# A change to a kernel

A Trainium2 kernel in raw Bass. Each change is traced through the code before it is run; then its result is given, and at the end why.

## The inputs

From the reference program:

~~~python
D_MODEL = 1024
BATCH = 1
SEQ = 512
DEPTH = 2
CHUNK = 64
N_META = 16
D_FF = 2816
N_BRANCH = 3
BRANCH_W = 512
RW_HEADS = 8
RW_HEAD = 64
RW_LORA_W = 64
RW_LORA_A = 64
RW_LORA_G = 128
RW_COLS = 3 * BRANCH_W + RW_LORA_W + RW_LORA_A + RW_LORA_G
RW_GN_EPS = 64e-5
ML_HEADS = 4
ML_HEAD = 128
ML_CONV = 4
ML_CHUNK = 64
ML_COLS = 4 * BRANCH_W + 2 * ML_HEADS
DSA_HEADS = 8
DSA_HEAD = 64
DSA_LATENT = 128
IDX_HEADS = 8
IDX_HEAD = 64
TOPK_MAX = 256
QBLOCK = 128
DSA_COLS = BRANCH_W + DSA_LATENT + IDX_HEADS * IDX_HEAD + IDX_HEAD + IDX_HEADS
GATE_COLS = N_BRANCH * D_MODEL
N_IN = RW_COLS + ML_COLS + DSA_COLS + GATE_COLS
NORM_EPS = 1e-6
kernel_name = "hybrid_rwkv7_mlstm_dsa_macaron_encoder"
_drawn_inputs = setup_inputs
def setup_inputs(seed: int = 0) -> dict:
    key = jax.random.key(seed)
    ks = iter(jax.random.split(key, 32))
    f32 = jnp.float32
    def nrm(shape, scale):
        return jax.random.normal(next(ks), shape, f32) * scale
    return {
        "x": nrm((BATCH, SEQ, D_MODEL), 1.0),
        "meta_tokens": nrm((N_META, D_MODEL), 1.0),
        "norm_gain": 1.0 + nrm((DEPTH, 6, D_MODEL), 0.02),
        "ffn_w_in": nrm((DEPTH, 2, D_MODEL, 2 * D_FF), D_MODEL ** -0.5),
        "ffn_w_out": nrm((DEPTH, 2, D_FF, D_MODEL), D_FF ** -0.5),
        "w_in": nrm((DEPTH, D_MODEL, N_IN), D_MODEL ** -0.5),
        "rw_mu": jax.random.uniform(next(ks), (DEPTH, RW_COLS), f32),
        "rw_w0": jnp.linspace(-6.5, -1.5, BRANCH_W, dtype=f32) + nrm((DEPTH, BRANCH_W), 0.1),
        "rw_w_up": nrm((DEPTH, RW_LORA_W, BRANCH_W), RW_LORA_W ** -0.5),
        "rw_a0": nrm((DEPTH, BRANCH_W), 0.1),
        "rw_a_up": nrm((DEPTH, RW_LORA_A, BRANCH_W), RW_LORA_A ** -0.5),
        "rw_g_up": nrm((DEPTH, RW_LORA_G, BRANCH_W), RW_LORA_G ** -0.5),
        "rw_k_k": 0.85 + nrm((DEPTH, BRANCH_W), 0.02),
        "rw_k_a": 1.0 + nrm((DEPTH, BRANCH_W), 0.02),
        "rw_r_k": nrm((DEPTH, RW_HEADS, RW_HEAD), 0.1),
        "rw_gn_gain": 1.0 + nrm((DEPTH, BRANCH_W), 0.02),
        "rw_gn_bias": nrm((DEPTH, BRANCH_W), 0.02),
        "ml_conv_w": nrm((DEPTH, ML_CONV, 2 * BRANCH_W), ML_CONV ** -0.5),
        "ml_conv_b": nrm((DEPTH, 2 * BRANCH_W), 0.02),
        "ml_i_bias": nrm((DEPTH, ML_HEADS), 0.1),
        "ml_f_bias": jnp.linspace(3.0, 6.0, ML_HEADS, dtype=f32) + nrm((DEPTH, ML_HEADS), 0.1),
        "ml_norm_gain": 1.0 + nrm((DEPTH, BRANCH_W), 0.02),
        "dsa_kv_norm": 1.0 + nrm((DEPTH, DSA_LATENT), 0.02),
        "dsa_w_uk": nrm((DEPTH, DSA_HEADS, DSA_HEAD, DSA_LATENT), DSA_HEAD ** -0.5),
        "dsa_w_uv": nrm((DEPTH, DSA_HEADS, DSA_LATENT, DSA_HEAD), DSA_LATENT ** -0.5),
        "w_branch": nrm((DEPTH, N_BRANCH, BRANCH_W, D_MODEL), BRANCH_W ** -0.5),
        "w_out": nrm((DEPTH, D_MODEL, D_MODEL), D_MODEL ** -0.5),
    }
def setup_inputs(seed=0):
    import zlib
    import numpy as np
    out = dict(_drawn_inputs(seed))
    spreads = {}
    factors = {'rw_k_k': 3.073,
     'rw_gn_gain': 2.938,
     'ml_conv_b': 2.812,
     'ml_i_bias': 64.0,
     'ml_norm_gain': 2.836,
     'dsa_kv_norm': 3.766}
    for name, (base, spread) in spreads.items():
        noise = np.random.default_rng([zlib.crc32(name.encode()), seed]).standard_normal(out[name].shape)
        drawn = base * np.exp(spread * noise) if base else spread * noise
        out[name] = __import__('jax').numpy.asarray(drawn.astype(out[name].dtype))
    for name, factor in factors.items():
        out[name] = (out[name] * factor).astype(out[name].dtype)
    return out
~~~

## The kernel

This version passes the check below. Parts that the changes do not touch are left out, as marked.

~~~python
import math
from contextlib import ExitStack
import numpy as np
import concourse.bass as bass
from concourse import mybir
F32 = mybir.dt.float32
F32R = mybir.dt.float32r
ALU = mybir.AluOpType
ACT = mybir.ActivationFunctionType
AX = mybir.AxisListType.X
ds = bass.ds
P = 128
D_MODEL, SEQ, N_META, DEPTH, D_FF = 1024, 512, 16, 2, 2816
T = SEQ + N_META
# ... lines 15 to 40 left out
QT = [(0, N_META)] + [(N_META + P * j, P) for j in range(SEQ // P)]
ST_ = [(s, min(P, T - s)) for s in range(0, T, P)]
class Chain:
# ... lines 44 to 52 left out
    def leave(self, count):
        assert self.n - self.start == self.per, (self.n - self.start, self.per)
        self.n = self.start + count * self.per
        self.base = 0
def build_program(nc, x, meta_tokens, norm_gain, ffn_w_in, ffn_w_out, w_in, rw_mu, rw_w0, rw_w_up,
# ... lines 58 to 61 left out
    with ctx:
# ... lines 63 to 67 left out
        def S(name):
            if name not in named:
                if len(named) == len(signals):
                    signals.append(sem(f"signal{len(signals)}"))
                named[name] = signals[len(named)]
            return named[name]
# ... lines 74 to 76 left out
        PS = ctx.enter_context(nc.psum_tensor("PS", [P, 8, 512], F32))
# ... lines 78 to 83 left out
        ones = sb(ctx, "ones", [P, P])
# ... lines 85 to 130 left out
        class Params:
# ... lines 132 to 134 left out
            def load(self, sp, l):
                pa, pb = self.pa, self.pb
                come = S("params_come")
                sp.dma_start(pa[0:48, :], norm_gain[ds(l, 1)].rearrange("a g (k p) -> (a g k) p", p=P)).then_inc(come, 16)
                sp.dma_start(pa[48:80, :], ml_conv_w[ds(l, 1)].rearrange("a g (k p) -> (a g k) p", p=P)
                             ).then_inc(come, 16)
                sp.dma_start(pa[80:88, :], ml_conv_b[ds(l, 1)].rearrange("a (k p) -> (a k) p", p=P)).then_inc(come, 16)
                at = 0
                for src in (rw_mu, rw_w0, rw_a0, rw_k_k, rw_k_a, None, rw_gn_gain, rw_gn_bias,
                            ml_norm_gain, dsa_kv_norm):
                    if src is None:
                        sp.dma_start(pb[at:at + 4, :], rw_r_k[ds(l, 1)].rearrange(
                            "a (k b) p -> (a k) (b p)", b=2)).then_inc(come, 16)
                        at += 4
                        continue
                    n = src.shape[-1] // P
                    sp.dma_start(pb[at:at + n, :], src[ds(l, 1)].rearrange("a (k p) -> (a k) p", p=P)
                                 ).then_inc(come, 16)
                    at += n
                assert at == G_END - G_MU
# ... lines 155 to 163 left out
        def phase_start(st):
            xt = sb(st, "xt", [P, 5, D_MODEL])
            firstp = Params(st)
            with nc.Block() as block:
                @block.sync
                def _(sp):
                    sp.dma_start(xt[0:N_META, 0, :], meta_tokens).then_inc(loaded, 16)
                    for j in range(4):
                        sp.dma_start(xt[:, 1 + j, :], x[0, j * P:(j + 1) * P, :]).then_inc(loaded, 16)
                    firstp.load(sp, 0)
                @block.gpsimd
                def _(g):
# ... lines 176 to 179 left out
                    g.memset(ones[:], 1.0)
# ... lines 181 to 229 left out
        class Lead:
# ... lines 231 to 242 left out
            def scalar(self, act, between=None):
                nc.scalar.activation(self.rq[:, 0], ones[:, 0:8], ACT.Sqrt).then_inc(S("table"), 1)
# ... lines 245 to 268 left out
            def column_sums(self, src, first, last):
                for j, (t0, n) in enumerate(ST_):
                    ins = nc.tensor.matmul(self.sums[0:n, 64 * j:64 * j + 64], src[:, t0:t0 + n], ones[:, 0:64],
# ... lines 272 to 280 left out
            def occupy(self, pe, count):
                for _ in range(count):
                    nc.tensor.matmul(self.idle, ones[:], ones[:], start=True, stop=True)
            def tensor_post(self, pe):
                self.column_sums(ssq[:, 2], True, False)
                self.column_sums(ssq[:, 1], False, True).then_inc(S("summed"), 1)
                self.occupy(pe, 4)
                self.spread_out(pe, 0)
                self.occupy(pe, 12 if self.later else 8 if self.pre is not None else 0)
            def tensor_square(self, pe, k):
                pe.wait_ge(S("squares"), k + 1)
                if not self.later:
                    self.column_sums(self.ring[k % 2], k == 0, k == KD - 1).then_inc(S("h_summed"), 1)
                    self.occupy(pe, 1 if k < KD - 1 else 4)
                    return
                for a in range(2):
                    last = nc.tensor.matmul(self.wide_sums[:, a], ones[:], self.ring[k % 2][:, a * H2:(a + 1) * H2],
# ... lines 298 to 385 left out
        def phase_ffn(hh, hl, l, which, pre, gain):
            with ExitStack() as st:
# ... lines 388 to 401 left out
                with nc.Block() as block:
                    @block.sync
                    def _(sp):
                        def load(n, r, src):
                            sp.wait_ge(S("split"), n + 1)
                            sp.sem_inc(S("asked"), 1)
                            sp.dma_start(W[:, r, 0:src.shape[1]], src).then_inc(landed[r], 16)
                        sp.sem_inc(S("split"), R)
                        for n, (t, k0) in enumerate(first):
                            load(n, n % R, wi[:, k0:k0 + 4, t // 2 * P + t % 2 * D_FF:t // 2 * P + t % 2 * D_FF + P])
                        if nextp:
                            nextp.load(sp, sp.snap(1 - l))
                        with sp.Fori(1, NI) as i:
                            for s in range(4):
                                c = sp.snap((2 * i + s // 2) * P + (s % 2) * D_FF)
                                for q in range(2):
                                    load(8 * i + 2 * s + q, (2 * s + q) % R, wi[:, 4 * q:4 * q + 4, ds(c, P)])
                        for u in range(NOUT):
                            (k0, nk), c = PARTS[u % len(PARTS)], u // len(PARTS) * P
                            load(NIN + u, u % R, wo[:, k0:k0 + nk, c:c + P])
# ... lines 422 to 434 left out
                    def _(pe):
# ... lines 436 to 484 left out
                        else:
                            pe.wait_ge(S("out_put"), KD - 3)
                            lead.occupy(pe, 7)
# ... lines 488 to 552 left out
        def phase_merge(gates, y_of, mh, ml, l, gain, st):
# ... lines 554 to 562 left out
            units = [("b", 0, m, 0) for m in range(KD)]
            for s in (1, 2):
                for m in range(KD):
                    units += [("g", s, m, 0), ("g", s, m, 4), ("b", s, m, 0)]
            units += [("o", 0, m, k0) for m in range(KD) for k0 in (0, 4)]
            NU = len(units)
            at_unit = {u: i for i, u in enumerate(units)}
# ... lines 570 to 574 left out
            with nc.Block() as block:
                @block.sync
                def _(sp):
                    for u, (kind, s, m, k0) in enumerate(units):
# ... lines 579 to 591 left out
                def _(act):
# ... lines 593 to 608 left out
                    for u in range(NU + R):
# ... lines 610 to 615 left out
                        kind, s, m, k0 = units[u - R]
# ... lines 617 to 623 left out
                def _(pe):
                    for u, (kind, s, m, k0) in enumerate(units):
# ... lines 626 to 655 left out
                    for _ in range(7):
                        nc.tensor.matmul(PS[:, 0, 0:P], ones[:], ones[:], start=True, stop=True)
# ... lines 658 to 686 left out
        def phase_end(st):
            ot = sb(st, "ot", [P, 4, D_MODEL])
            with nc.Block() as block:
                @block.tensor
                def _(pe):
                    for j in range(4):
                        for q in range(2):
# ... lines 694 to 696 left out
                            for f in range(4):
                                last = nc.tensor.transpose(PS[:, n % 4, f * P:(f + 1) * P],
                                                           h[:, 4 * q + f, N_META + j * P:N_META + (j + 1) * P],
# ... lines 700 to 713 left out
        def phase_rwkv(pj, pj_dsa, tok, y_of, l, st):
# ... lines 715 to 762 left out
            with nc.Block() as block:
                @block.sync
                def _(sp):
                    for u in range(dense.RING):
                        dense.load(sp, u)
                    for dst, src in ((lora[0:64], rw_w_up), (lora[64:P], rw_a_up), (gup[:], rw_g_up)):
                        sp.dma_start(dst, src[ds(l, 1)].rearrange("a k n -> (a k) n")).then_inc(loaded, 16)
                    for u in range(dense.RING, dense.units):
                        dense.load(sp, u)
# ... lines 772 to 775 left out
                def _(g):
# ... lines 777 to 779 left out
                    for u in range(dense.units):
                        dense.low(g, u)
                @block.vector
                def _(v):
# ... lines 784 to 789 left out
                    def mix(i):
                        t = ORDER[i]
                        v.wait_ge(S("d_out"), i + 1)
# ... lines 793 to 838 left out
                    nc.vector.tensor_copy(tok[0:N_META, 0], PS[0:N_META, 0, 0:16])
                    own(nc.vector.tensor_copy(tok[:, 1:5], PS[:, 0, 16:80].rearrange("p (j c) -> p j c", c=16)))
                @block.scalar
                def _(act):
# ... lines 843 to 851 left out
                    lead.scalar(act, lambda act, k: dense.after(act, 0 if k is None else 4, False)
                                if k in (None, 5) else None)
                    dense.after(act, 8, False)
                    dense.after(act, 12, False)
                    dense.after(act, 16)
# ... lines 857 to 859 left out
                    for given in range(20, 44, 4):
                        dense.after(act, given)
                    dense.after(act, 44)
                    sigmoid(0)
                    sigmoid(1)
                    dense.after(act, 48)
                    sigmoid(2)
                    sigmoid(3)
                    dense.after(act, 52)
                    sigmoid(4)
                    sigmoid(5)
                    dense.after(act, 56)
                    sigmoid(6)
                    sigmoid(7)
                    dense.after(act, 60)
                    act.wait_ge(S("mixed"), 6)
                    nc.scalar.activation(pj[:, T_G], pj[:, T_G], ACT.Sigmoid)
                    dense.after(act, 64)
                    act.wait_ge(S("kappa"), 4)
                    nc.scalar.activation(s4[:], kh, ACT.Square).then_inc(S("kappa_squares"), 1)
                    dense.after(act, 68)
                    dense.after(act, 72)
                    act.wait_ge(S("logs"), 1)
                    decay(s3[:], s2[:], -DECAY)
                    dense.after(act, 76)
                    decay(s1[:], s1[:], DECAY)
                    dense.after(act, 80)
                    act.wait_ge(S("decays"), 1)
                    decay(s2[:], s2[:], DECAY)
                    dense.after(act, 84)
                    act.wait_ge(S("kappa_recip"), 1)
                    nc.scalar.activation(rq[:], rq[:], ACT.Sqrt).then_inc(S("kappa_rsqrt"), 1)
                    for given in range(88, 152, 4):
                        dense.after(act, given)
# ... lines 894 to 896 left out
                    for given in range(152, 196, 4):
                        dense.after(act, given)
                @block.tensor
                def _(pe):
# ... lines 901 to 922 left out
                    lead.occupy(pe, 8)
                    dense.leading_pair(pe, S("u_low"))
                    dense.blocks(pe, 24)
                    dense.blocks(pe, 4)
                    pe.wait_ge(loaded, 48)
                    pe.wait_ge(S("th"), 1)
                    for i in range(0, 8, 2):
                        lora_up(i)
                        lora_up(i + 1)
                        dense.blocks(pe, 4)
                    dense.blocks(pe, 4)
                    dense.blocks(pe, 4)
# ... lines 935 to 937 left out
                    dense.blocks(pe, 24)
                    for m in range(4):
                        spread_out(m)
                        dense.blocks(pe, 8)
                    dense.blocks(pe, KD * dense.tiles - dense.given)
                    pe.wait_ge(S("d_out"), dense.tiles)
# ... lines 944 to 1272 left out
        class Dense:
            UK, RING = 4, 3
            def __init__(self, st, wv, columns, put, banks, pair=False):
                self.W = sb(st, "dW", [P, self.RING, self.UK, P])
                self.WH = sb(st, "dW_high", [P, self.RING, self.UK, P], F32R)
                self.WL = sb(st, "dW_low", [P, self.RING, self.UK, P], F32R)
                self.wv, self.columns, self.put = wv, columns, put
                self.tiles = len(columns)
                self.bank = [banks[t % len(banks)] for t in range(self.tiles)]
                self.freed = [max([x + 1 for x in range(t) if self.bank[x] == self.bank[t]], default=0)
                              for t in range(self.tiles)]
                self.per = KD // self.UK
                self.units = self.tiles * self.per
                self.given, self.split, self.emptied, self.lowered = 0, 0, 0, 0
                self.order = [(t, k0) for t in range(self.tiles) for k0 in range(0, KD, self.UK)]
# ... lines 1288 to 1290 left out
                count = [0] * self.RING
                for u in range(self.units):
                    count[u % self.RING] += 16 * len(columns[self.order[u][0]])
                    self.arrivals.append(count[u % self.RING])
            def load(self, sp, u):
                r, (t, k0) = u % self.RING, self.order[u]
                if u >= self.RING:
                    sp.wait_ge(S("d_split"), u - self.RING + 1)
                for at, c, n in self.columns[t]:
                    sp.dma_start(self.W[:, r, :, at:at + n], self.wv[:, k0:k0 + self.UK, c:c + n]
                                 ).then_inc(landed[r], 16)
            def high(self, act, u):
                r = u % self.RING
                act.wait_ge(landed[r], self.arrivals[u])
                if u >= self.RING:
                    act.wait_ge(S("d_unit"), u - self.RING + 1)
                nc.scalar.activation(self.WH[:, r], self.W[:, r], ACT.Copy).then_inc(S("d_high"), 1)
            def low(self, g, u):
                r = u % self.RING
                g.wait_ge(S("d_high"), u + 1)
                g.tensor_tensor(self.WL[:, r], self.W[:, r], self.WH[:, r].bitcast(F32), ALU.subtract
                                ).then_inc(S("d_split"), 1)
            def lows(self, g, count):
                while self.lowered < min(self.units, count):
                    self.low(g, self.lowered)
                    self.lowered += 1
            def product(self, u, j):
                r, (t, k0) = u % self.RING, self.order[u]
                k = k0 + j
                bank = self.bank[t]
                m = sum(n for _, _, n in self.columns[t])
                for a in range(2):
                    half = slice(a * H2, (a + 1) * H2)
                    last = exact(PS[0:m, bank + a, 0:H2], self.WH[:, r, j, 0:m], self.WL[:, r, j, 0:m],
                                 uh[:, k, half], ul[:, k, half], k == 0, k == KD - 1)
                if j == self.UK - 1:
                    last.then_inc(S("d_unit"), 1)
            def leading_pair(self, pe, ready):
                for k in range(KD):
                    pe.wait_ge(ready, k + 1)
                    for t in range(2):
                        u = 2 * (k // self.UK) + t
                        if k % self.UK == 0:
                            pe.wait_ge(S("d_split"), u + 1)
                        self.product(u, k % self.UK)
                self.given += 2 * KD
            def blocks(self, pe, n):
                for i in range(self.given, self.given + n):
                    u = i // self.UK
                    t, k0 = self.order[u]
                    if i % self.UK == 0:
                        pe.wait_ge(S("d_split"), u + 1)
                        if k0 == 0 and self.freed[t]:
                            pe.wait_ge(S("d_out"), self.freed[t])
                    self.product(u, i % self.UK)
                self.given += n
            def after(self, act, given, whole=True):
                while whole and KD * (self.emptied + 1) <= given:
                    t = self.emptied
                    act.wait_ge(S("d_unit"), self.per * (t + 1))
                    bank = self.bank[t]
                    self.put(act, t, PS[:, bank:bank + 2, 0:H2]).then_inc(S("d_out"), 1)
                    self.emptied += 1
                while self.split < min(self.units, given // self.UK + self.RING):
                    self.high(act, self.split)
                    self.split += 1
        def phase_dsa(pj, tok, pj_ml, y_of, l, st):
            H = 8
            Q0, CKV, QI, KI = 0, 4, 5, 9
            qlat = sb(st, "qlat", [P, H, T])
            wuk = sb(st, "wuk", [P, 4, P])
            wuv = sb(st, "wuv", [P, H, 64])
            vh = sb(st, "vh", [P, 5, H * 64])
            wi = sb(st, "wi", [P, 5, H])
            relu = sb(st, "relu", [P, 2, T])
            score = sb(st, "score", [P, T])
            best = sb(st, "best", [P, 8])
            bias = sb(st, "bias", [P, 2, T])
            lg = sb(st, "lg", [P, 3, T])
            pt = sb(st, "pt", [P, 2, 5, P])
            stat = sb(st, "stat", [P, 3, 4])
            sq = lg[:, 2]
            flat = lambda b: PS[:, b:b + 2].rearrange("p a n -> p (a n)")
            ckv = pj[:, CKV]
            NQ = len(QT)
            put = lambda act, t, ps: nc.scalar.activation(halves(pj_ml[:, t]), ps, ACT.Copy)
            dense = Dense(st, w_in[ds(l, 1)].rearrange("a (k p) n -> p (a k) n", p=P),
# ... lines 1378 to 1403 stand in the diff
                    def index(j, hd):
                        t0, n = QT[j + 1]
                        s, b, q = j * H + hd, 64 * (hd % 2), hd % 2
                        if hd >= 2:
                            pe.wait_ge(S("relu"), s - 1)
                        elif j:
                            pe.wait_ge(S("logits_out"), (j - 1) * H + 7 + hd)
                        for k0, k1 in spans(t0 + n):
                            last = nc.tensor.matmul(flat(2 * q)[0:n, k0:k1], pj[b:b + 64, QI + hd // 2, t0:t0 + n],
                                                    pj[b:b + 64, KI, k0:k1], start=True, stop=True)
                        last.then_inc(S("index"), 1)
                    def logits(j, hd):
                        t0, n = QT[j]
                        e, q = j * H + hd, hd % 2
                        if hd < 2 and j + 1 < NQ:
                            pe.wait_ge(S("relu"), j * H + 7 + hd)
                        elif e >= 2:
                            pe.wait_ge(S("logits_out"), e - 1)
                        for k0, k1 in spans(t0 + n):
                            last = nc.tensor.matmul(flat(2 * q)[0:n, k0:k1], qlat[:, hd, t0:t0 + n],
                                                    pj[:, CKV, k0:k1], start=True, stop=True)
                        last.then_inc(S("logits"), 1)
                    def turn(j, hd):
                        n = QT[j][1]
                        e = j * H + hd
# ... lines 1429 to 1436 stand in the diff
                            last = nc.tensor.transpose(dst, lg[0:n, e % 3, k0:k0 + kn], ident[0:n, 0:n])
                        last.then_inc(S("probs_turned"), 1)
                    def values(j, a):
                        n = QT[j][1]
                        p = j * H // 2 + a
                        pe.wait_ge(S("probs_turned_out"), 2 * p + 2)
                        if p:
                            pe.wait_ge(S("y"), p)
                        for m in range(j + 1):
                            k0, kn = QT[m]
                            for b in range(2):
                                hd = 2 * a + b
                                last = nc.tensor.matmul(PS[64 * b:64 * b + 64, 5, 0:n], vh[0:kn, m, 64 * hd:64 * hd + 64],
# ... lines 1450 to 1460 stand in the diff
                        if hd >= 2:
                            pe.wait_ge(S("qlat"), hd - 1)
                        for a in range(2):
                            last = nc.tensor.matmul(PS[:, 2 * m + a, 0:H2], wuk[b:b + 64, hd // 2],
# ... lines 1465 to 1471 stand in the diff
                        nc.tensor.matmul(PS[0:n, j], pj[:, CKV, t0:t0 + n], wuv[:].rearrange("p a d -> p (a d)"),
                                         start=True, stop=True).then_inc(S("vh_made"), 1)
                    pe.wait_ge(S("vh"), 4)
                    index(0, 0)
                    index(0, 1)
                    dense.blocks(pe, START[1])
                    for j, (t0, n) in enumerate(QT):
                        if j + 1 < NQ:
                            index(j, 2)
                            index(j, 3)
                            if j == 0:
                                dense.blocks(pe, START[2])
                            for hd in range(4, H):
                                index(j, hd)
                            logits(j, 0)
                            logits(j, 1)
                        for hd in range(H):
                            before, between = share(j * H + hd)
                            what = ahead(j, hd + 2)
                            if what:
                                (logits if what[0] == "logits" else index)(*what[1:])
                            dense.blocks(pe, before)
                            turn(j, hd)
                            dense.blocks(pe, between)
                            if hd % 2:
                                values(j, hd // 2)
                @block.scalar
                def _(act):
                    def relus(j, hd):
                        s, q = j * H + hd, hd % 2
                        n1, nk1 = QT[j + 1][1], sum(QT[j + 1])
                        act.wait_ge(S("index"), s + 1)
                        if s >= 2:
                            act.wait_ge(S("scored"), s - 1)
                        nc.scalar.activation(relu[0:n1, q, 0:nk1], flat(2 * q)[0:n1, 0:nk1], ACT.Relu
                                             ).then_inc(S("relu"), 1)
                    def exponentials(j, hd):
                        n, nk = QT[j][1], sum(QT[j])
                        q = (j * H + hd) % 3
                        act.wait_ge(S("max"), j * H + hd + 1)
                        nc.scalar.activation(lg[0:n, q, 0:nk], lg[0:n, q, 0:nk], ACT.Exp,
                                             bias=stat[0:n, q, 1:2], accum_out=stat[0:n, q, 2:3]
                                             ).then_inc(S("exp"), 1)
                    def probabilities(j, hd):
                        n, nk = QT[j][1], sum(QT[j])
                        e = j * H + hd
                        q = e % 3
                        act.wait_ge(S("recip"), e + 1)
                        nc.scalar.activation(lg[0:n, q, 0:nk], lg[0:n, q, 0:nk], ACT.Copy, scale=stat[0:n, q, 3:4]
                                             ).then_inc(S("probs"), 1)
                    def turned_out(j, hd):
                        n = QT[j][1]
                        e = j * H + hd
                        q = e % 2
                        act.wait_ge(S("probs_turned"), e + 1)
                        if e >= 2:
                            act.wait_ge(S("value_made"), e // 2)
                        if j:
                            nc.scalar.activation(pt[:, q, 1:j + 1, 0:n], PS[:, 4, 0:j * P].rearrange(
                                "p (m n) -> p m n", n=P)[:, :, 0:n], ACT.Copy)
                        nc.scalar.activation(pt[0:N_META, q, 0, 0:n], meta(j)[:, 0:n], ACT.Copy
                                             ).then_inc(S("probs_turned_out"), 1)
                    def values_out(j, a):
                        t0, n = QT[j]
# ... lines 1536 to 1541 stand in the diff
                        act.wait_ge(S("qlat_made"), hd + 1)
# ... lines 1543 to 1550 stand in the diff
                            if j == 0:
                                relus(0, 0)
                                relus(0, 1)
                                dense.after(act, START[0] + START[1])
                            relus(j, 2)
                            relus(j, 3)
                            if j:
                                values_out(j - 1, H // 2 - 1)
                            else:
                                dense.after(act, sum(START))
                            for hd in range(4, H):
                                relus(j, hd)
                        else:
                            values_out(j - 1, H // 2 - 1)
                        exponentials(j, 0)
                        for hd in range(H):
                            if hd + 1 < H:
                                exponentials(j, hd + 1)
                            probabilities(j, hd)
                            if hd and hd % 2 == 0:
                                values_out(j, hd // 2 - 1)
                            turned_out(j, hd)
                            dense.after(act, given_after[j * H + hd])
                            if hd >= 6 and j + 2 < NQ:
                                relus(j + 1, hd - 6)
                    values_out(NQ - 1, H // 2 - 1)
                @block.vector
                def _(v):
                    own = Chain(v, dve_own)
                    assert TOPK == 16 * H
                    def scores(j):
                        n, nk = QT[j][1], sum(QT[j])
                        for hd in range(H):
                            s, q = (j - 1) * H + hd, hd % 2
                            v.wait_ge(S("relu"), s + 1)
                            if hd == 0:
                                own(nc.vector.tensor_scalar(score[0:n, 0:nk], relu[0:n, q, 0:nk], wi[0:n, j, hd:hd + 1],
                                                            None, ALU.mult))
                            else:
                                own(nc.vector.scalar_tensor_tensor(
                                    out=score[0:n, 0:nk], in0=relu[0:n, q, 0:nk], scalar=wi[0:n, j, hd:hd + 1],
                                    in1=score[0:n, 0:nk], op0=ALU.mult, op1=ALU.add))
                            v.sem_inc(S("scored"), 1)
                        own(nc.vector.memset(score[0:64, nk - 64:nk], FILL))
                    def select(j):
                        n, nk = QT[j][1], sum(QT[j])
                        own(nc.vector.max(best[0:n], score[0:n, 0:nk]))
# ... lines 1598 to 1604 stand in the diff
                    dense.lows(v, dense.RING)
                    for j, (t0, n) in enumerate(QT):
                        own(nc.vector.tensor_scalar(wi[0:n, j], tok[0:n, j, 0:H], 512.0 ** -0.5, None, ALU.mult))
                    own(nc.vector.memset(bias[:, 0, 0:N_META], 0.0))
                    for j, (t0, n) in enumerate(QT):
                        v.wait_ge(S("vh_made"), j + 1)
                        nc.vector.tensor_copy(vh[0:n, j], PS[0:n, j]).then_inc(S("vh"), 1)
                    dense.lows(v, dense.RING + START[0] // dense.UK)
                    for j, (t0, n) in enumerate(QT):
                        nk = t0 + n
                        more = j + 1 < NQ
                        if more:
                            scores(j + 1)
                        def maxima(hd):
                            e = j * H + hd
                            q = e % 3
                            v.wait_ge(S("logits"), e + 1)
                            if e >= 3:
                                v.wait_ge(S("probs_turned"), e - 2)
                            own(nc.vector.tensor_tensor_reduce(
                                out=lg[0:n, q, 0:nk], in0=flat(2 * (hd % 2))[0:n, 0:nk], in1=bias[0:n, j % 2, 0:nk],
                                scale=1.0, scalar=TAKEN, op0=ALU.add, op1=ALU.max, accum_out=stat[0:n, q, 0:1]))
                            v.sem_inc(S("logits_out"), 1)
                            own(nc.vector.tensor_scalar(stat[0:n, q, 1:2], stat[0:n, q, 0:1], -1.0, None, ALU.mult))
                            v.sem_inc(S("max"), 1)
                        maxima(0)
                        maxima(1)
                        for hd in range(H):
                            e = j * H + hd
                            q = e % 3
                            if more:
                                select(j + 1)
                            v.wait_ge(S("exp"), e + 1)
                            nc.vector.reciprocal(stat[0:n, q, 3:4], stat[0:n, q, 2:3]).then_inc(S("recip"), 1)
                            if hd + 2 < H:
                                maxima(hd + 2)
                            if more:
                                select(j + 1)
                            dense.lows(v, dense.RING + (given_after[e - 1] if e else sum(START)) // dense.UK)
                        if more:
                            nk1 = sum(QT[j + 1])
                            b1 = bias[:, (j + 1) % 2]
                            own(nc.vector.tensor_scalar(b1[:, 0:nk1], score[:, 0:nk1], TAKEN, NEG,
                                                        ALU.not_equal, ALU.mult))
                            own(nc.vector.memset(b1[0:64, nk1 - 64:nk1], NEG))
        def phase_mlstm(pj, tok, gates, y_of, l, st):
            H = 4
            MQ, MK, MV, MO = 0, 4, 8, 12
            NS = len(ST_)
            cv = sb(st, "cv", [P, 8, T])
            vt = sb(st, "vt", [P, NS, BW])
            bsum, msum, tmp4 = (sb(st, n, [4, T]) for n in ("bsum", "msum", "tmp4"))
            weights = sb(st, "weights", [P, T])
            dd = sb(st, "dd", [P, 3, T])
            gi, gf = weights[0:4], dd[0:4, 2]
            one4 = ones[0:4, 0:1].broadcast_to([4, T])
            ibf = sb(st, "ibf", [4, 2])
            at = sb(st, "at", [P, NS, 4])
            nmb = sb(st, "nmb", [P, H, T])
            ss = sb(st, "ss", [P, 2, T])
            den, floor = (sb(st, n, [P, 4 * len(ST_)]) for n in ("den", "floor"))
            hq = cv[:, MQ:MQ + 4]
            rq = sb(st, "ml_rq", [P, 4 * len(ST_)])
            flat = lambda b: PS[:, b:b + 2].rearrange("p a n -> p (a n)")
            hy = y_of[1]
            put = lambda act, t, ps: nc.scalar.activation(halves(gates[:, t]), ps, ACT.Copy)
            dense = Dense(st, w_in[ds(l, 1)].rearrange("a (k p) n -> p (a k) n", p=P),
                          [((0, C_GATE + P * t, P),) for t in range(KD)], put, (6, 2, 6, 2, 6, 2, 6, 6))
            steps = [(hd, i) for hd in range(H) for i in range(NS)]
            START = (16, 6, 34)
            PER_STEP = (2, 2, 2, 1, 1) + (0,) * (len(steps) - NS)
            given = [sum(START) + sum(PER_STEP[0:e + 1]) for e in range(len(steps))]
            assert given[-1] == KD * dense.tiles
            SHIFT = 512 - P
            out_bank = lambda hd: 4 + 2 * (hd % 2)
            sums = lambda hd: PS[:, out_bank(hd), 64:64 + 4 * NS]
            hsums = lambda hd: PS[:, out_bank(hd), 128:128 + 4 * NS]
            shifted = lambda b: flat(b)[:, SHIFT:SHIFT + T]
            pair = lambda b: PS[:, b:b + 2, 0:H2]
            SPREAD = (4, 0, 4, 0)
# ... lines 1685 to 1688 left out
            with nc.Block() as block:
                @block.sync
                def _(sp):
                    for c, src in enumerate((ml_i_bias, ml_f_bias)):
                        sp.dma_start(ibf[:, c:c + 1], src[ds(l, 1)].rearrange("a h -> h a")).then_inc(loaded, 16)
                    for u in range(dense.units):
                        dense.load(sp, u)
                @block.tensor
                def _(pe):
# ... lines 1698 to 1708 left out
                    def values(e):
# ... lines 1710 to 1712 left out
                        if i == 0 and hd == 1:
                            pe.wait_ge(S("d_out"), dense.tiles)
# ... lines 1715 to 1721 left out
                    def column_sums(dst, src, hd, name):
                        for j, (t0, n) in enumerate(ST_):
                            last = nc.tensor.matmul(dst[0:n, 4 * j + hd:4 * j + hd + 1], src[:, t0:t0 + n],
                                                    ones[:, 0:1], start=True, stop=True, skip_group_check=True)
# ... lines 1726 to 1752 left out
                    dense.blocks(pe, KD)
                    pe.wait_ge(S("gates_in"), 2)
                    dense.blocks(pe, START[0] - KD)
# ... lines 1756 to 1759 left out
                    dense.blocks(pe, START[1])
# ... lines 1761 to 1772 left out
                    dense.blocks(pe, START[2])
# ... lines 1774 to 1780 left out
                    for e, (hd, i) in enumerate(steps):
                        if e == 0:
                            pe.wait_ge(S("d_out"), 6)
                        if e + 1 < len(steps):
                            scores(e + 1)
                        dense.blocks(pe, PER_STEP[e])
# ... lines 1787 to 1799 left out
                def _(g):
                    lowered = 0
                    while lowered < min(dense.units, dense.RING + sum(START) // dense.UK):
                        dense.low(g, lowered)
                        lowered += 1
                    for e, (hd, i) in enumerate(steps):
# ... lines 1806 to 1810 left out
                        while lowered < min(dense.units, dense.RING + (given[e - 1] if e else sum(START)) // dense.UK):
# ... lines 1812 to 1937 left out
                def _(act):
# ... lines 1939 to 1949 left out
                    dense.after(act, 0)
# ... lines 1951 to 1958 left out
                    dense.after(act, 4)
                    nc.scalar.activation(pj[:, MO:MO + 4], pj[:, MO:MO + 4], ACT.Sigmoid).then_inc(S("o_gate"), 1)
                    dense.after(act, 8)
                    dense.after(act, 12)
                    act.wait_ge(S("floor_log"), 1)
                    nc.scalar.activation(bsum[:], bsum[:], ACT.Exp).then_inc(S("floor_exp"), 1)
                    dense.after(act, 16)
# ... lines 1966 to 1968 left out
                    dense.after(act, 20)
                    dense.after(act, 24)
                    for m in range(8):
                        dense.after(act, 24 + 4 * m)
                        silu(m)
                    dense.after(act, sum(START))
# ... lines 1975 to 1979 left out
                    def root(first, last, count):
                        act.wait_ge(S("h_recip"), count)
                        r = rq[:].rearrange("p (j h) -> p j h", h=H)[:, :, first:last]
                        nc.scalar.activation(r, r, ACT.Sqrt).then_inc(S("h_rsqrt"), 1)
                    for e, (hd, i) in enumerate(steps):
# ... lines 1985 to 1995 left out
                        if e:
                            dense.after(act, given[e - 1])
# ... lines 1998 to 2059 left out
~~~

## The check

Each version is built for the chip and then run in the instruction-level simulator with its race detector on. The run must end, and the outputs must be finite and agree with the reference within bounds. A version can fail by a data race, a semaphore race, a deadlock, NaN or inf, wrong values, a read of memory that it has not written, or a refusal by the build. The simulator fills memory that was never written with NaN and refuses most reads of bytes that still belong to an earlier tile. The race detector takes semaphore waits and drains, with what follows from them, as order. Queue order serves between TensorE's matmuls and transposes, except in the row-tile case below; on another engine it does not order a compute instruction's write after an earlier compute instruction's read, whatever the distance. It also counts as data races, when nothing orders them, two engines on one PSUM bank and 32-partition quadrant, reads included; two matmuls from different row tiles of one tiling mode into one bank and quadrant; and two Pool instructions in which different Q7 cores both read or both write the same 16 partitions, the cores being counted from each operand's start partition. A wait on an engine's compute instruction covers its earlier compute instructions. Most reads of SBUF or PSUM bytes last written under another tensor's name are refused, padding included.

## Change 1, to the kernel above

~~~diff
--- before.py
+++ after.py
@@ -1378,26 +1378,28 @@
                           [((0, RW_COLS + P * t, P),) for t in range(16)], put, (6,))
             START = (8, 4, 4)
             TWO, THREE = ((2, 2), (2, 2)), ((1, 2), (1, 2), (1, 1))
-            PER_STEP = (TWO + THREE + TWO + TWO + THREE + TWO + TWO) * 2 + ((0, 0),) * H
+            PER_STEP = (THREE + THREE + TWO) * 2 + TWO + THREE + TWO + TWO + THREE + TWO + TWO + ((1, 0),) * H
             share = lambda e: PER_STEP[e]
             given_after = [sum(START) + sum(sum(share(i)) for i in range(e + 1)) for e in range(NQ * H)]
             assert given_after[-1] == 16 * KD
             def spans(nk):
                 return ((0, min(nk, 512)),) + (((512, nk),) if nk > 512 else ())
             def meta(j):
-                return PS[0:N_META, 6, 0:P] if j == NQ - 1 else PS[0:N_META, 4, 3 * P:4 * P]
+                return PS[0:N_META, 5, 3 * P:4 * P] if j == NQ - 1 else PS[0:N_META, 4, 3 * P:4 * P]
             def ahead(j, hd):
                 return ("logits", j, hd) if hd < H else ("index", j + 1, hd - H) if j + 2 < NQ else (
                     "logits", j + 1, hd - H) if j + 1 < NQ else None
             with nc.Block() as block:
                 @block.sync
                 def _(sp):
+                    for u in range(dense.RING):
+                        dense.load(sp, u)
                     for b in range(2):
                         sp.dma_start(wuk[64 * b:64 * b + 64],
                                      dsa_w_uk[ds(l, 1)].rearrange("o (a b) d c -> b d (o a) c", b=2)[b]
                                      ).then_inc(loaded, 16)
                     sp.dma_start(wuv[:], dsa_w_uv[ds(l, 1)].rearrange("o h c d -> c (o h) d")).then_inc(loaded, 16)
-                    for u in range(dense.units):
+                    for u in range(dense.RING, dense.units):
                         dense.load(sp, u)
                 @block.tensor
                 def _(pe):
@@ -1429,8 +1431,6 @@
                         pe.wait_ge(S("probs"), e + 1)
                         if e >= 1:
                             pe.wait_ge(S("probs_turned_out"), e)
-                        if hd == 0 and j == NQ - 1:
-                            pe.wait_ge(S("d_out"), dense.tiles)
                         for m in range(j + 1):
                             k0, kn = QT[m]
                             dst = meta(j)[:, 0:n] if m == 0 else PS[0:kn, 4, (m - 1) * P:(m - 1) * P + n]
@@ -1450,11 +1450,17 @@
                                                         pt[0:kn, b, m, 0:n], start=m == 0, stop=m == j,
                                                         skip_group_check=True)
                         last.then_inc(S("value_made"), 1)
+                    def occupy(count):
+                        for _ in range(count):
+                            nc.tensor.matmul(PS[:, 7, 0:P], ones[:], ones[:], start=True, stop=True)
+                    occupy(3)
                     pe.wait_ge(S("ckv_squares"), 1)
                     for a in range(2):
                         last = nc.tensor.matmul(PS[:, a, 0:H2], ones[:], sq[:, a * H2:(a + 1) * H2],
                                                 start=True, stop=True)
                     last.then_inc(S("ckv_sum"), 1)
+                    occupy(6)
+                    dense.blocks(pe, 4)
                     pe.wait_ge(loaded, 48)
                     for hd in range(H):
                         b, m = 64 * (hd % 2), hd % 2 + 1
@@ -1465,7 +1471,7 @@
                                                     pj[b:b + 64, Q0 + hd // 2, a * H2:(a + 1) * H2],
                                                     start=True, stop=True)
                         last.then_inc(S("qlat_made"), 1)
-                    dense.blocks(pe, START[0])
+                    dense.blocks(pe, START[0] - 4)
                     pe.wait_ge(S("ckv"), 1)
                     pe.wait_ge(S("qlat"), H)
                     for j, (t0, n) in enumerate(QT):
@@ -1536,6 +1542,7 @@
                         act.wait_ge(S("value_made"), j * H // 2 + a + 1)
                         nc.scalar.activation(y_of[2][:, a, t0:t0 + n], PS[:, 5, 0:n], ACT.Copy).then_inc(S("y"), 1)
                     nc.scalar.activation(sq, ckv, ACT.Square).then_inc(S("ckv_squares"), 1)
+                    dense.after(act, 0)
                     act.wait_ge(S("ckv_recip"), 1)
                     nc.scalar.activation(rs[:], rs[:], ACT.Sqrt).then_inc(S("ckv_rsqrt"), 1)
                     for hd in range(H):
@@ -1543,8 +1550,6 @@
                         m = hd % 2 + 1
                         nc.scalar.activation(halves(qlat[:, hd]), PS[:, 2 * m:2 * m + 2, 0:H2], ACT.Copy,
                                              scale=0.125).then_inc(S("qlat"), 1)
-                        if hd == 3:
-                            dense.after(act, 0)
                     dense.after(act, START[0])
                     for j, (t0, n) in enumerate(QT):
                         if j + 1 < NQ:
@@ -1598,7 +1603,9 @@
                         own(nc.vector.match_replace(score[0:n, 0:nk], best[0:n], score[0:n, 0:nk], TAKEN))
                     v.wait_ge(S("ckv_sum"), 1)
                     own(nc.vector.tensor_scalar(halves(rs[:]), PS[:, 0:2, 0:H2], 1.0 / P, EPS, ALU.mult, ALU.add))
+                    dense.lows(v, 1)
                     nc.vector.reciprocal(rs[:], rs[:]).then_inc(S("ckv_recip"), 1)
+                    dense.lows(v, 2)
                     v.wait_ge(S("ckv_rsqrt"), 1)
                     nc.vector.scalar_tensor_tensor(out=ckv, in0=ckv, scalar=prm[:, G_KVN:G_KVN + 1], in1=rs[:],
                                                    op0=ALU.mult, op1=ALU.mult).then_inc(S("ckv"), 1)
~~~

### Trace

1. The hunks in order.
   - `PER_STEP`: a new distribution of dense blocks over the 40 steps, the last eight now `(1, 0)`.
   - `meta(4)`: moves from bank 6 columns 0:128 to bank 5 columns 384:512, partitions 0:16.
   - Sync: dense loads 0..2 go ahead of the `wuk`/`wuv` loads. Semaphores `landed[r]` and `loaded`.
   - `turn`: the wait on `d_out` for `dense.tiles` is removed.
   - Tensor: new `occupy`, writing bank 7 columns 0:128; `occupy(3)`, `occupy(6)` and `dense.blocks(pe, 4)` before `loaded`; later `START[0] - 4`.
   - Scalar: `dense.after(act, 0)` moves to just after the ckv square.
   - Vector: `dense.lows(v, 1)` and `dense.lows(v, 2)` around the reciprocal. Semaphores `d_high`, `d_split`.

2. `PER_STEP` count. TWO has 2 entries and sum 8; THREE has 3 entries and sum 3+3+2 = 8. `(THREE + THREE + TWO) * 2` gives 16 entries, sum 48. The next seven groups give 16 entries, sum 56. The tail gives 8 entries, sum 8. With `START` at 16 the total is 128 = 16*8, over 40 entries. The assert `given_after[-1] == 16 * KD` holds.

3. Does the early dense start deadlock? Sync loads units 0..2 with no wait, since `if u >= self.RING` is false. Scalar issues the square, then `high` 0..2, each waiting only for `landed[r]`. Vector waits `ckv_sum`, runs its `tensor_scalar`, then `low(0)` waits `d_high` 1. PE raises `ckv_sum` before `dense.blocks(pe, 4)`, whose only wait is `d_split` 1. Vector goes on to the reciprocal while scalar finishes its highs and waits `ckv_recip`. No cycle. `low(1)` needs `d_high` 2, which scalar raises before its `ckv_recip` wait. Closed.

4. Do dense counts still meet? After the first 4 blocks `given` is 4; four more make 8, tile 0 whole, `d_unit` 2. Scalar's `dense.after(act, 8)` waits for 2 and empties tile 0, issuing highs 3 and 4. `high(3)` waits `d_unit` 1 and its landing. Sync's load 3 waits `d_split` 1, which `low(0)` gives. The later `dense.lows(v, dense.RING)` continues from `lowered` = 2. Closed.
   A middle trip, e=16: `given_after[15]` = 64, so vector lowers up to 3 + 64//4 = 19 units, scalar having issued 19 highs at e=15. PE's block 64 is unit 16 and needs `d_split` 17. That was already met by step 15's supply or is met at this one, because neither feeder waits on that block.
   The last: `given_after[31]` = 120. Scalar empties tile 14 there, making `d_out` 15, and block 120 (tile 15) waits exactly `d_out` 15 at e=32. Blocks 120..127 go one per step; the last `dense.after` with 128 waits `d_unit` 32, reached at e=39. Closed.

5. `occupy`: `PS[:, 7, 0:P]` from `ones` [P,P], written in `phase_start`. Bank 7 is half of the dense pair (6,7). The first dense product in it has `k == 0`, the group start, and follows on PE; by the Trainium skill (TensorE: Matmul & The Clock Gate) matmuls start and complete in program order. Scalar first reads banks 6 and 7 after `d_unit` 2, and the qlat products use banks 2..5. No other engine is on bank 7 then. Closed.

6. With `d_out` no longer awaited in `turn`, does anything of the last step still use bank 6? `turn(4, hd)` now writes bank 4 and bank 5 only, and `index` and `logits` use banks 0..3. Dense tile 15 is alone in 6 and 7. The removed wait guarded only the old meta place. Closed for bank 6; bank 5 is next.

7. Who else uses bank 5? PE in `values`: `PS[64 * b:64 * b + 64, 5, 0:n]`. Scalar in `values_out`: `PS[:, 5, 0:n]` with n=128. Columns 0:128 and 384:512 are disjoint, but the Trainium skill (PSUM — Partial Sum Buffer) says two engines collide by bank and 32-partition quadrant, whatever the columns. Meta is in quadrant 0, which both also use. Accumulation is not hurt: each `values` group runs m=0..4 with no transpose between on PE.

8. Is `values(4, a)` ordered after scalar's read of meta? It waits `probs_turned_out` 2p+2; for p=16 that is 34, so `turned_out(4, 1)` has finished. It also waits `y` 16. Closed.

9. Is `turn(4, hd)` ordered after scalar's `values_out`?
   - hd=0: scalar runs `values_out(3, 3)` before `exponentials(4, 0)` and so before `probabilities(4, 0)`. PE waits `probs` 33, which covers it. Closed.
   - hd=1: no values read lies between. Closed.
   - hd=2, e=34: scalar's order is `exponentials(4, 3)`, `probabilities(4, 2)` (making `probs` 35), `values_out(4, 0)` reading bank 5, then `turned_out(4, 2)`. PE's order after `values(4, 0)` is `logits(4, 4)`, one dense block, then `turn(4, 2)`, waiting `probs` 35 and `probs_turned_out` 34. Both can be met before `values_out(4, 0)` starts: `probs` 35 comes from the instruction in front of it, and 34 from `turned_out(4, 1)`. The m=0 transpose then writes `PS[0:16, 5, 384:512]`.

10. Could another wait between give the order? `logits(4, 4)` waits `logits_out` 35, from `maxima(4, 2)`. Vector issues that after `exp` 33 and with `logits` 35 and `probs_turned` 32; none depends on `values_out(4, 0)`. The dense block is 122: 122 % 4 = 2, so no wait at all. Its predecessors 120 and 121 waited at most `d_out` 15 and `d_split` 31, supplied without that read. `y` 17 is awaited only in `values(4, 1)`, after `turn(4, 3)`. So scalar's read and PE's write on bank 5, quadrant 0 are unordered. The same holds at hd=4 against `values_out(4, 1)` and hd=6 against `values_out(4, 2)`. In the earlier layout this turn touched banks 4 and 6, which `values_out` never reads.

11. Remaining place: the reciprocal after `low(0)`. The `tensor_scalar` through `own` precedes both, and the printed lines do not show `Chain.__call__`; nothing there is claimed. `low` touches only dense tiles, so it cannot disturb `rs`.

12. The counts, the early dense start and the warm-up matmuls hold. The fault is the move of `meta(4)` into bank 5. From e=34 on, even heads put a PE transpose beside scalar's `values_out` read in one bank and quadrant with no semaphore between. The missing order does not depend on timing, so a PSUM bank race is forecast as the first failure.

Verdict before the run: it fails with a data race (chance of passing: 4 in 100).

### Result

The version failed with a data race.

~~~text
PsumBankConflict: PSUM bank conflict (core 0): Activation READ(PS) and the earlier PE WRITE(PS) both use PSUM bank 5, partitions 0-31, and nothing orders them: the earlier instruction is PE instruction #7867 and engine Activation is only synchronized with PE instructions through #7858.
Prior Instruction I-10219 :  PE Matmult wait:S[signal16]>=34 out=[dt.float32@PS_set+2944:[[4096, 16], [1, 128]]] in=[dt.float32@ident_1_set:[[128, 128], [1, 128]], dt.float32@lg_1_set+528:[[1584, 128], [1, 16]]] start_tensor_calc=True stop_tensor_calc=True is_transpose=True tile_size=(128, 32) tile_position=(0, 0) 
Current Instruction I-10874 : ACT Activation wait:S[signal17]>=17 out=[dt.float32@y_dsa_1_set+400:[[2112, 128], [1, 128]]] in=[dt.float32@PS_set+2560:[[4096, 128], [1, 128]], 0, 1, 0] func=ActivationFunctionType.Copy  update:S[signal18]++1
~~~

## Trying a fix

Steps 9 and 10 found this fault. PE #7867, offset 2944, is `turn(4, 2)`'s meta transpose under `signal16` 34; the Activation, offset 2560 to `y_dsa` +400, is `values_out(4, 0)`. A repair must order each `turn(4, hd)` behind the preceding `y` count.

~~~diff
--- before.py
+++ after.py
@@ -1432,4 +1432,6 @@
                         if e >= 1:
                             pe.wait_ge(S("probs_turned_out"), e)
+                        if j == NQ - 1:
+                            pe.wait_ge(S("y"), e // 2)
                         for m in range(j + 1):
                             k0, kn = QT[m]
~~~

For e = 34, 36 and 38 the wait asks for `y` 17, 18 and 19, raised by the very reads that raced; e = 32 asks for 16, already supplied. The risk is a deadlock, but Scalar issues `values_out` before `turned_out` of the same head and needs only `value_made`, raised earlier on PE. The dense groups still end on multiples of 8, so no block before a turn waits on a later emptying. A hidden second fault remains possible. Chance of passing: 90 in 100.

The patched version passed the check.

The run confirms that the wait on `y` orders the bank 5 transposes behind Scalar's reads, and that no second fault stops the check; the patched version was not run on a chip. It cures the fault. The text before the run says that a repair must order each `turn(4, hd)` behind `y`; that is too strict. Only the turns at hd = 2, 4 and 6 lacked the order, and a place for `meta(4)` in a bank that `values_out` does not read also avoids this conflict. The wait gives up the overlap of `values_out(4, a)` with the next even head's transposes; at e = 32 and at odd heads the wait adds no order. The new meta place, the schedule and the early dense start stay.

## Why change 1 failed

The deciding rule is the PSUM page's: two engines collide by bank and 32-partition quadrant, whatever the columns. Before the change `meta(4)` lay in bank 6, which `values_out` never reads, and the `d_out` wait kept it behind the last dense tile's emptying. A chip could be harmed: that page measures `PSUM_COLLISION` and mostly wrong read data when the accesses overlap. How often they would overlap here is not run.

The trace in hindsight. The forecast was right. Steps 9 and 10 decided it, and step 7 had supplied the bank-and-quadrant rule.

The recounts agree: 40 entries with sum 112 plus 16 give 128, `given_after[15]` is 64, `given_after[31]` is 120, and `logits(4, 4)` waits `logits_out` 35.

The patched version keeps the new `PER_STEP`, the early dense blocks, the `occupy` matmuls, the split `lows` and `meta(4)` in bank 5, so the closings of steps 3, 4, 5, 8 and 11 stand in the simulator. The further conflicts named at hd = 4 and hd = 6 were not reached by the message; the same added wait orders them, with `y` 18 and 19.

To carry over. When a PSUM scratch area moves into free columns of another bank, list every engine that touches that bank and quadrant, reads and writes alike. Then check that each pair of accesses from two engines is ordered by some wait, or by what follows from one, and that the wait covers the access itself, not just the instruction issued in front of it.
